# Gated convolution mixer, then a routed top-two mixture-of-experts feed-forward layer

A Trainium2 kernel in raw Bass, and a series of changes to it. Each change is traced through the code, then its result is given.

The kernel normalises 1024 rows and 16 meta rows, projects them into five roles per 128-channel group, runs gated convolutions, projects back out and adds the input, then routes each row to two of 32 experts. fp32 operands are split into a high and a low part (`wi_hi`/`wi_lo`, `ring`, `xt_hi`/`xt_lo`), and `three` forms a product of split operands from three matmuls accumulated in a PSUM bank. Expert weights arrive in 12 chunks through two staging areas seen as `raw`, pass through a six-place `ring`, and are consumed slot by slot in a run-time loop whose work ends at `last`. SP issues the plain loads and stores, Pool the gathers and scatters and the low parts of the projection weights, ACT and DVE the other splits and most elementwise work, and PE the transposes and matmuls. The engines are ordered by counting semaphores such as `part_h`, `part_l`, `used`, `hid_done` and `xt_l`.

## The inputs

The reference program's inputs, by name, type and shape:

~~~text
x: float32 [1, 1024, 1024]
meta_tokens: float32 [16, 1024]
norm_mix_g: float32 [1, 1024]
w_in: float32 [1, 1024, 2560]
conf_dw_w: float32 [1, 31, 512]
conf_dw_b: float32 [1, 512]
conf_ln_g: float32 [1, 512]
conf_ln_b: float32 [1, 512]
sc_conv_w: float32 [1, 3, 512]
w_out: float32 [1, 1024, 1024]
norm_ffn_g: float32 [1, 1024]
w_router_group: float32 [1, 1024, 4]
b_router_group: float32 [1, 4]
w_router_expert: float32 [1, 1024, 32]
b_router_expert: float32 [1, 32]
w_exp_gate: float32 [1, 32, 1024, 512]
w_exp_up: float32 [1, 32, 1024, 512]
w_exp_down: float32 [1, 32, 512, 1024]
final_norm_g: float32 [1024]
~~~

## The kernel

This version passes the check below. Parts that the changes do not touch are left out, as marked.

~~~python
import concourse.bass as bass
from concourse import mybir
from concourse.alu_op_type import AluOpType as ALU
ACT = mybir.ActivationFunctionType
AX = mybir.AxisListType
F32 = mybir.dt.float32
F32R = mybir.dt.float32r
I32 = mybir.dt.int32
U32 = mybir.dt.uint32
P = 128
D = 1024
KD = D // P
META = 16
SEQ = 1024
NT = SEQ // P
TG = META + SEQ
CW = 512
NJ = CW // P
TAPS, STAPS = 31, 3
PAD = TAPS - 1 - META
ROLES = 5
GL, UU, CC, VV, BB = range(ROLES)
NX = 4
BLK = [(0, 348), (348, 346), (694, 346)]
NCH = TAPS + 3 + STAPS
CB, LG, LB, SW = TAPS, TAPS + 1, TAPS + 2, TAPS + 3
NG, NEG = 4, 8
NE = NG * NEG
NL = NG + NE
F = 512
KF = F // P
GUC, DNC = 8, 4
NC = GUC + DNC
RING = 6
MAXB = 2 * SEQ // P
MAX_LAST = NE + MAXB - 2
SLOTS = MAX_LAST + 4
EPS = 1e-6
OOB = 4096
class Tally:
    def __init__(self, eng, sem):
        self.eng, self.sem, self.n, self.term = eng, sem, 0, None
    def value(self):
        return self.n if self.term is None else self.term + self.n
    def step(self, ins):
        ins.then_inc(self.sem, 1)
        self.n += 1
        self.eng.wait_ge(self.sem, self.value())
    def loop(self, i, per, first=0):
        self.saved, self.per, self.first = self.n, per, first
        self.term = (i - first) * per if first else i * per
    def end(self, trips):
        assert self.n - self.saved == self.per, (self.n - self.saved, self.per)
        self.n = self.saved + self.per * trips
        self.term = None
def trunk(nc, x, meta, w_in, chan, g_mix, w_out, g_ffn, w_rt, b_rt, w_gate, w_up, w_down, g_fin, out):
    hn_rows = nc.dram_tensor("hn_rows", (SEQ, D), F32).ap()
    y_rows = nc.dram_tensor("y_rows", (2 * SEQ, D), F32).ap()
    R1, R2, R3, R4, ST, SM = 0, 66560, 107520, 140288, 157056, 206208
    base0 = (nc.sbuf_base + 31) // 32 * 32
    def at(name, shape, dt, offset):
        return nc.alloc_sbuf_tensor_at(name, shape, dt, offset=base0 + offset)
    class Bump:
        def __init__(self, start, end):
            self.o, self.end = start, end
        def __call__(self, name, shape, dt=F32):
            n = 4
            for s in shape[1:]:
                n *= s
            t = at(name, shape, dt, self.o)
            self.o += (n + 31) // 32 * 32
            assert self.o <= self.end, (name, self.o, self.end)
            return t
# ... lines 74 to 128 left out
    sel2 = r("sel2", [P, NT, NEG])
    key = r("key", [P, NT, NEG])
    o1 = r("o1", [P, NT, NEG])
    o2 = r("o2", [P, NT, NEG])
    vec = r("vec", [P, 12, NT])
    wk = r("wk", [P, 2, NT])
    wk_hi = r("wk_hi", [P, 2, NT], F32R)
    wk_lo = r("wk_lo", [P, 2, NT], F32R)
    w_inv = r("w_inv", [P, SLOTS])
    dd = r("dd", [P, 2, NT])
    dd_i = r("dd_i", [P, 2, NT], I32)
    sl_i = r("sl_i", [P, 2, NT], I32)
    ro_i = r("ro_i", [P, 2, NT], I32)
    sl_f = r("sl_f", [P, 2, NT])
    ro_f = r("ro_f", [P, 2, NT])
    nblk = r("nblk", [P, NE])
    s_end = r("s_end", [P, NE])
    s_beg = r("s_beg", [P, NE])
    junk = r("junk", [P, NE])
    tab = r("tab", [P, 1])
    raw = at("raw", [P, ST // 4 + NC * D], F32, R1)
    ring = [at(f"ring{i}", [P, 2, D], F32R, R1 + NC * D * 4 + 8 * D * i if i < 2 else R2 + 8 * D * (i - 2)) for i in range(RING)]
    xt_hi = at("xt_hi", [P, KD, P], F32R, R2 + 8 * D * (RING - 2))
    xt_lo = at("xt_lo", [P, KD, P], F32R, R2 + 8 * D * (RING - 2) + D * 4)
    r = Bump(R4, ST)
    ht_hi = r("ht_hi", [P, KF, P], F32R)
    ht_lo = r("ht_lo", [P, KF, P], F32R)
    x_g = r("x_g", [P, D])
    y_sb = r("y_sb", [P, D])
    hid = r("hid", [P, F])
    sil = r("sil", [P, F])
    r = Bump(R1, R3)
    ys = r("ys", [P, NT, 2, D])
    f_sq = r("f_sq", [P, D])
    g_fin_b = at("g_fin_b", [P, D], F32, R2 + 8 * D * (RING - 2))
    stage = at("stage", [P, NC, D], F32, ST)
    r = Bump(SM, SM + 6624)
    ident = r("ident", [P, P])
    ones_cw = r("ones_cw", [P, P])
    chan_sb = r("chan_sb", [P, NJ * NCH])
    logit = r("logit", [P, NT, NL])
    w_rt_sb = r("w_rt_sb", [P, KD, NL])
    b_rt_b = r("b_rt_b", [P, NL])
    stat = r("stat", [P, 3, 32])
    eps = r("eps", [P, 1])
    gidx = r("gidx", [P, SLOTS], I32)
    sidx = r("sidx", [P, SLOTS], I32)
    wgt = r("wgt", [P, SLOTS])
    gidx_cur = r("gidx_cur", [P, 1], I32)
    sidx_cur = r("sidx_cur", [P, 1], I32)
    slot_expert = r("slot_expert", [1, SLOTS], I32)
    slot_even = r("slot_even", [1, SLOTS], I32)
    expert_last = r("expert_last", [1, NE], I32)
    ps = nc.alloc_psum_tensor("ps", [P, 8, 512], F32)
    def sem(name):
        return nc.alloc_semaphore(name)
    param_in = [sem(f"param_in{i}") for i in range(5)]
    g2_in = sem("g2_in")
    g3_in = sem("g3_in")
    x_full = [sem(f"x_full{i}") for i in range(NX)]
    wi_full = [sem(f"wi_full{i}") for i in range(ROLES)]
    wo_full = [sem(f"wo_full{i}") for i in range(KD)]
    xr_full = [sem(f"xr_full{i}") for i in range(2)]
    hn_out = [sem(f"hn_out{i}") for i in range(2)]
    st_full = [sem(f"st_full{i}") for i in range(NC)]
    consts = sem("consts")
    rconsts = sem("rconsts")
# ... lines 196 to 201 left out
    scaled = sem("scaled")
    turned = sem("turned")
    xh_done = sem("xh_done")
    xl_done = sem("xl_done")
    wi_h = sem("wi_h")
    wi_l = sem("wi_l")
    proj = sem("proj")
    ev_act = sem("ev_act")
    ev_dve = sem("ev_dve")
    conv_done = sem("conv_done")
    mean_done = sem("mean_done")
    cent_done = sem("cent_done")
    sq_done = sem("sq_done")
    var_done = sem("var_done")
    std_done = sem("std_done")
    nrm_done = sem("nrm_done")
    silu_done = sem("silu_done")
    wo_h = sem("wo_h")
    wo_l = sem("wo_l")
# ... lines 221 to 233 left out
    ranks = sem("ranks")
    inv_in = sem("inv_in")
    inv_out = sem("inv_out")
    tab_in = sem("tab_in")
    tab_out = sem("tab_out")
    tables = sem("tables")
    part_h = sem("part_h")
    part_l = sem("part_l")
    used = sem("used")
    idx_ok = sem("idx_ok")
    xg_zero = sem("xg_zero")
    gathered = sem("gathered")
    xt_done = sem("xt_done")
    xt_h = sem("xt_h")
    xt_l = sem("xt_l")
    sil_done = sem("sil_done")
    hid_done = sem("hid_done")
    ht_done = sem("ht_done")
    ht_h = sem("ht_h")
# ... lines 253 to 258 left out
    o_done = sem("o_done")
    o_out = [sem(f"o_out{i}") for i in range(2)]
    EV_A, EV_D = 6, 9
    WO_SLOT = [5, 6, 7, 8, 9, 10, 11, 0]
    A0C, BC, FC = 0, 9, 17
    def bank(q, b):
        return ps[:, (3 * q + b) % 8, :]
    def rows(t):
        return mix[:, :, bass.ds(t * P, P)] if not isinstance(t, int) else mix[:, :, t * P:(t + 1) * P]
    def raw_chunk(even, c):
        if isinstance(even, int):
            o = even * (ST // 4) + c * D
            return raw[:, o:o + D]
        return raw[:, bass.ds(even * (ST // 4) + c * D, D)]
    def half(h):
        return slice(512 * h, 512 * h + 512)
    def quarter(q):
        return slice(256 * q, 256 * q + 256)
    def split8(ap):
        return ap.rearrange("p (k c) -> p k c", c=P)
    block_cm = nc.Block()
    block = block_cm.__enter__()
    @block.sync
    def _(sp):
        sp.wait_ge(meta_zero, 1)
        sp.dma_start(x_in[0:META, 0, :], meta).then_inc(x_full[0], 16)
        sp.dma_start(g_mix_b[:], g_mix.partition_broadcast(P)).then_inc(param_in[0], 16)
        for n in range(1, NX):
            sp.dma_start(x_in[:, n, :], x[(n - 1) * P:n * P, :]).then_inc(x_full[n], 16)
        sp.dma_start(stage[:, GL, :], w_in[GL]).then_inc(wi_full[GL], 16)
        for n in range(NX, NT + 1):
            if n == NT:
                sp.dma_start(stage[:, UU, :], w_in[UU]).then_inc(wi_full[UU], 16)
            sp.wait_ge(scaled, n - NX + 1)
            sp.dma_start(x_in[:, n % NX, :], x[(n - 1) * P:n * P, :]).then_inc(x_full[n % NX], 16)
        sp.dma_start(chan_sb[:], chan).then_inc(param_in[1], 16)
        for q in (CC, VV, BB):
            sp.dma_start(stage[:, q, :], w_in[q]).then_inc(wi_full[q], 16)
        for k in range(KD - 1):
            sp.dma_start(stage[:, WO_SLOT[k], :], w_out[k * P:(k + 1) * P, :]).then_inc(wo_full[k], 16)
        sp.dma_start(w_rt_sb[:], w_rt.rearrange("(k p) n -> p k n", p=P)).then_inc(param_in[2], 16)
        sp.dma_start(b_rt_b[:], b_rt.partition_broadcast(P)).then_inc(param_in[3], 16)
        with sp.Fori(0, NJ - 1) as j:
            for q in range(ROLES):
                sp.wait_ge(wi_l, ROLES * j + q + 1)
                sp.dma_start(stage[:, q, :], w_in[bass.ds(ROLES * j + ROLES + q, 1)].rearrange("a p n -> (a p) n")).then_inc(wi_full[q], 16)
        sp.wait_ge(wi_l, ROLES * NJ)
        sp.dma_start(stage[:, WO_SLOT[7], :], w_out[7 * P:8 * P, :]).then_inc(wo_full[7], 16)
        sp.wait_ge(proj, NJ * ROLES * 3)
        sp.dma_start(g_ffn_b[:], g_ffn.partition_broadcast(P)).then_inc(g2_in, 16)
        for t in range(2):
            sp.dma_start(x_res[:, t, :], x[t * P:(t + 1) * P, :]).then_inc(xr_full[t], 16)
        def load_chunk(e, c, even):
            if c < GUC:
                src, k, q = (w_up if c % 2 else w_gate), KD, c // 2
            else:
                src, k, q = w_down, KF, c - GUC
            if isinstance(e, int):
                ap = src[e].rearrange("(p k) f -> p (k f)", k=k)
            else:
                ap = src[bass.ds(e, 1)].rearrange("a (p k) f -> (a p) (k f)", k=k)
            if not isinstance(e, int) or e:
                sp.wait_ge(st_full[c], e * 16)
            sp.dma_start(raw_chunk(even, c), ap[:, q * D:(q + 1) * D]).then_inc(st_full[c], 16)
        sp.wait_ge(wo_l, KD)
        for c in range(NC):
            load_chunk(0, c, 1)
        with sp.Fori(0, 3) as i:
            for par in range(2):
                sp.wait_ge(hn_done, 2 * i + par + 1)
                sp.dma_start(hn_rows[bass.ds((2 * i + par) * P, P), :], hn[:, par, :]).then_inc(hn_out[par], 16)
                sp.dma_start(x_res[:, par, :], x[bass.ds((2 * i + par + 2) * P, P), :]).then_inc(xr_full[par], 16)
        for t in (6, 7):
            sp.wait_ge(hn_done, t + 1)
            sp.dma_start(hn_rows[t * P:(t + 1) * P, :], hn[:, t % 2, :]).then_inc(hn_out[t % 2], 16)
        sp.wait_ge(op_done, NT)
        for c in range(NC):
            load_chunk(1, c, 0)
        sp.wait_ge(tables, 1)
        def last_slot(e):
            return sp.value_load(expert_last[0:1, bass.ds(e, 1)] if not isinstance(e, int) else expert_last[0:1, e:e + 1],
                                 min_val=0, max_val=MAX_LAST)
        def load_gate_up(e, even):
            slot = last_slot(e - 2)
            for c in range(GUC):
                sp.wait_ge(part_l, slot * NC + c + 1)
                load_chunk(e, c, even)
        def load_down(e, even):
            slot = last_slot(e - 2)
            for c in range(GUC, NC):
                sp.wait_ge(part_l, slot * NC + NC + c + 1)
                load_chunk(e, c, even)
        load_gate_up(2, 1)
        with sp.Fori(0, (NE - 4) // 2) as i:
            load_gate_up(2 * i + 3, 0)
            load_down(2 * i + 2, 1)
            load_gate_up(2 * i + 4, 1)
            load_down(2 * i + 3, 0)
        load_gate_up(NE - 1, 0)
        load_down(NE - 2, 1)
        load_down(NE - 1, 0)
        last = sp.value_load(expert_last[0:1, NE - 1:NE], min_val=NE - 1, max_val=MAX_LAST)
        sp.wait_ge(xt_l, last + 2)
        sp.wait_ge(used, last * NC + GUC - DNC)
        sp.dma_start(g_fin_b[:], g_fin.partition_broadcast(P)).then_inc(g3_in, 16)
        sp.wait_ge(y_out, last * 16 + 16)
        for t in range(NT):
            for k in range(2):
                sp.dma_start(ys[:, t, k, :], y_rows[k * SEQ + t * P:k * SEQ + (t + 1) * P, :]).then_inc(ys_full[t], 16)
        for t in range(NT):
            sp.wait_ge(o_done, t + 1)
# ... lines 370 to 373 left out
    def _(pool):
# ... lines 375 to 379 left out
        nc.gpsimd.memset(ones_cw[:], 1.0 / CW).then_inc(consts, 1)
        def wi_low(q, count):
            pool.wait_ge(wi_h, count)
            nc.gpsimd.tensor_tensor(wi_lo[:, q, :], stage[:, q, :], wi_hi[:, q, :].bitcast(F32), ALU.subtract).then_inc(wi_l, 1)
        with pool.Fori(0, NJ) as j:
            for q in range(ROLES):
                wi_low(q, ROLES * j + q + 1)
        for k in range(KD):
            pool.wait_ge(wo_h, k + 1)
            nc.gpsimd.tensor_tensor(wo_lo[:, k, :], stage[:, WO_SLOT[k], :], wo_hi[:, k, :].bitcast(F32),
                                    ALU.subtract).then_inc(wo_l, 1)
        pool.wait_ge(var_done, 2)
        own.step(nc.gpsimd.memset(ones[:], 1.0))
# ... lines 393 to 410 left out
        def column(table, g):
            return table[:, g:g + 1] if isinstance(g, int) else table[:, bass.ds(g, 1)]
        def gather(g, copies):
            if not isinstance(g, int) or g:
                pool.wait_ge(xt_done, g)
            nc.gpsimd.tensor_copy(gidx_cur[:], column(gidx, g)).then_inc(idx_ok, 1)
            pool.wait_ge(idx_ok, copies)
            nc.gpsimd.indirect_dma_start(out=x_g[:], out_offset=None, in_=hn_rows,
                                         in_offset=bass.IndirectOffsetOnAxis(ap=gidx_cur[:, 0:1].bitcast(U32), axis=0),
                                         bounds_check=g + SEQ - 1, oob_is_err=False).then_inc(gathered, 16)
        def scatter(g, copies):
            if not isinstance(g, int) or g:
                pool.wait_ge(y_out, g * 16)
            nc.gpsimd.tensor_copy(sidx_cur[:], column(sidx, g)).then_inc(idx_ok, 1)
            pool.wait_ge(idx_ok, copies)
            pool.wait_ge(y_ev, g + 1)
            nc.gpsimd.indirect_dma_start(out=y_rows,
                                         out_offset=bass.IndirectOffsetOnAxis(ap=sidx_cur[:, 0:1].bitcast(U32), axis=0),
                                         in_=y_sb[:], in_offset=None,
                                         bounds_check=g + 2 * SEQ - 1, oob_is_err=False).then_inc(y_out, 16)
        for g in range(3):
            gather(g, g + 1)
# ... lines 433 to 442 left out
    def _(act):
        own = Tally(act, act_own)
        act.wait_ge(eps_ok, 1)
        def mean_root(src, junk_out, column, done):
            ssq = stat[:, 0, bass.ds(column, 1)] if not isinstance(column, int) else stat[:, 0, column:column + 1]
            rt = stat[:, 1, bass.ds(column, 1)] if not isinstance(column, int) else stat[:, 1, column:column + 1]
            own.step(nc.scalar.activation(junk_out, src, ACT.Square, accum_out=ssq))
            nc.scalar.activation(rt, ssq, ACT.Sqrt, bias=eps[:], scale=1.0 / D).then_inc(done, 1)
        def a0_root(n, buf, full):
            act.wait_ge(x_full[buf], full)
            mean_root(x_in[:, buf, :], x_sq[:], n, root)
        def a0_hi(n, par, t0, w):
            act.wait_ge(turned, n + 1)
            for b in range(2):
                o = xn_hi[:, 4 * b:4 * b + 4, t0:t0 + w] if isinstance(t0, int) else xn_hi[:, 4 * b:4 * b + 4, bass.ds(t0, w)]
                ins = nc.scalar.copy(o, split8(ps[:, 4 + 2 * par + b, :])[:, :, 0:w])
            ins.then_inc(xh_done, 1)
        def wi_split(q, full):
            act.wait_ge(wi_full[q], full)
            nc.scalar.copy(wi_hi[:, q, :], stage[:, q, :]).then_inc(wi_h, 1)
        a0_root(0, 0, 16)
        a0_root(1, 1, 16)
# ... lines 465 to 473 left out
        def body_a(j, split_next):
            for b, (t0, n) in enumerate(BLK):
                act.wait_ge(proj, 15 * j + b + 1)
                nc.scalar.activation(sig[:, t0:t0 + n], bank(GL, b)[:, 0:n], ACT.Sigmoid).then_inc(ev_act, 1)
            if split_next:
                wi_split(GL, 16 * j + 32)
                act.wait_ge(proj, 15 * j + 6)
                wi_split(UU, 16 * j + 32)
            for b, (t0, n) in enumerate(BLK):
                act.wait_ge(proj, 15 * j + 6 + b + 1)
                nc.scalar.copy(c_sb[:, t0:t0 + n], bank(CC, b)[:, 0:n]).then_inc(ev_act, 1)
            if split_next:
                wi_split(CC, 16 * j + 32)
                act.wait_ge(proj, 15 * j + 12)
                wi_split(VV, 16 * j + 32)
                act.wait_ge(proj, 15 * j + 15)
                wi_split(BB, 16 * j + 32)
        with act.Fori(0, NJ - 1) as j:
            body_a(j, True)
        body_a(NJ - 1, False)
        act.wait_ge(proj, NJ * 15)
        for k in range(KD):
            act.wait_ge(wo_full[k], 16)
            nc.scalar.copy(wo_hi[:, k, :], stage[:, WO_SLOT[k], :]).then_inc(wo_h, 1)
        def m_split(t, par):
            if not isinstance(t, int) or t >= 2:
                act.wait_ge(op_done, t - 1)
            nc.scalar.copy(m_hi[:, par], rows(t)).then_inc(mh_done, 1)
        def squares(h):
            for j in range(NJ):
                act.wait_ge(cent_done, h * NJ + j + 1)
                nc.scalar.activation(sq[:, h, j, :], mix[:, j, half(h)], ACT.Square).then_inc(sq_done, 1)
        def deviation(h):
            act.wait_ge(var_done, h + 1)
            nc.scalar.activation(std[:, h, :], ps[:, 6 + h, :], ACT.Sqrt, bias=eps[:]).then_inc(std_done, 1)
        def ln_silu(q):
            act.wait_ge(nrm_done, q + 1)
            for j in range(NJ):
                c = j * NCH
                ins = nc.scalar.activation(mix[:, j, quarter(q)], mix[:, j, quarter(q)], ACT.Silu,
                                           bias=chan_sb[:, c + LB:c + LB + 1], scale=chan_sb[:, c + LG:c + LG + 1])
            ins.then_inc(silu_done, 1)
            act.wait_ge(silu_done, q + 1)
# ... lines 517 to 526 left out
        def b_root(t):
            act.wait_ge(h_done, t + 1)
            mean_root(rows(t), split8(b_sq[:]), t + BC, hroot)
        def hnt_copy(t):
            act.wait_ge(hturned, t + 1)
            for b in range(2):
                ins = nc.scalar.copy(hn_t[:, 4 * b:4 * b + 4, :], split8(ps[:, 4 + b, :]))
            ins.then_inc(hnt_done, 1)
        b_root(0)
        with act.Fori(0, 3) as i:
            own.loop(i, 2)
            for k in range(2):
                m_split(2 * i + 2 + k, k)
                hnt_copy(2 * i + k)
                b_root(2 * i + 1 + k)
            own.end(3)
        hnt_copy(6)
        b_root(7)
        hnt_copy(7)
        act.wait_ge(exp_in, 1)
        nc.scalar.activation(g_ex[:], g_sh[:], ACT.Exp).then_inc(exp_out, 1)
        act.wait_ge(exp_in, 2)
        nc.scalar.activation(vec[:, 5, :], vec[:, 4, :], ACT.Exp).then_inc(exp_out, 1)
        def split(n, place, c, e, even):
            if not isinstance(n, int) or n >= RING:
                act.wait_ge(used, n - RING + 1)
            act.wait_ge(st_full[c], e * 16 + 16)
            nc.scalar.copy(ring[place % RING][:, 0, :], raw_chunk(even, c)).then_inc(part_h, 1)
        def xt_copy(count):
            act.wait_ge(xt_done, count)
            for b in range(2):
                ins = nc.scalar.copy(xt_hi[:, 4 * b:4 * b + 4, :], ps[:, 4 + b, :].rearrange("p (k c) -> p k c", c=P))
            ins.then_inc(xt_h, 1)
        def ht_copy(s):
            act.wait_ge(ht_done, s + 1)
            nc.scalar.copy(ht_hi[:], ps[:, 6, :].rearrange("p (k c) -> p k c", c=P)).then_inc(ht_h, 1)
        def y_copy(s, count, copies):
            act.wait_ge(used, count)
            act.wait_ge(idx_ok, copies)
            for n in range(2):
                ins = nc.scalar.activation(y_sb[:, 512 * n:512 * n + 512], ps[:, 2 + n, :], ACT.Copy,
                                           scale=wgt[:, bass.ds(s, 1)])
            ins.then_inc(y_ev, 1)
        act.wait_ge(op_done, NT)
# ... lines 571 to 574 left out
        def expert_of(g):
            e, even = (t[0:1, bass.ds(g, 1)] if not isinstance(g, int) else t[0:1, g:g + 1] for t in (slot_expert, slot_even))
            return act.value_load(e, min_val=0, max_val=NE - 1), act.value_load(even, min_val=0, max_val=1)
        xt_copy(1)
        for c in range(2, GUC):
            split(c, c, c, 0, 1)
        act.wait_ge(used, GUC)
        nc.scalar.activation(sil[:], ps[:, 0, :], ACT.Silu).then_inc(sil_done, 1)
        xt_copy(2)
# ... lines 584 to 586 left out
        with act.Fori(0, MAX_LAST + 1) as s:
            with act.If(s < last):
                now, before, after = expert_of(s + 1), expert_of(s), expert_of(s + 2)
                n = s * NC + GUC
                for c in range(2, GUC):
                    if c == 6:
                        ht_copy(s)
                    split(n + c, 2 + c, c, *now)
                act.wait_ge(used, n + GUC)
                nc.scalar.activation(sil[:], ps[:, 0, :], ACT.Silu).then_inc(sil_done, 1)
                xt_copy(s + 3)
# ... lines 598 to 618 left out
    def _(dve):
# ... lines 620 to 624 left out
        def a0_scale(n):
            dve.wait_ge(root, n + 1)
            own.step(v.reciprocal(stat[:, 2, n:n + 1], stat[:, 1, n:n + 1]))
            v.scalar_tensor_tensor(out=x_sc[:, n % 2, :], in0=x_in[:, n % NX, :], scalar=stat[:, 2, n:n + 1], in1=g_mix_b[:],
                                   op0=ALU.mult, op1=ALU.mult).then_inc(scaled, 1)
        def a0_lo(n, t0, w):
            dve.wait_ge(xh_done, n + 1)
            for b in range(2):
                hi, lo = (a[:, 4 * b:4 * b + 4, t0:t0 + w] for a in (xn_hi, xn_lo))
                ins = v.tensor_tensor(lo, split8(ps[:, 4 + 2 * (n % 2) + b, :])[:, :, 0:w], hi.bitcast(F32), ALU.subtract)
            ins.then_inc(xl_done, 1)
        dve.wait_ge(param_in[0], 16)
        a0_scale(0)
# ... lines 638 to 643 left out
        dve.wait_ge(param_in[1], 16)
        def body_a(j, first, second):
            def const(k):
                return chan_sb[:, bass.ds(j * NCH + k, 1)] if not isinstance(j, int) else chan_sb[:, j * NCH + k:j * NCH + k + 1]
            def line(off):
                if isinstance(j, int):
                    return mix[:, off + j, :]
                return mix[:, bass.ds(j + off, 1), :].rearrange("p a t -> p (a t)")
# ... lines 652 to 664 left out
            for b, (t0, n) in enumerate(BLK):
                dve.wait_ge(ev_act, EV_A * (j + 1) + b + 1)
                dve.wait_ge(proj, 15 * j + 3 + b + 1)
                v.tensor_tensor(a_buf[:, PAD + t0:PAD + t0 + n], bank(UU, b)[:, 0:n], sig[:, t0:t0 + n],
                                ALU.mult).then_inc(ev_dve, 1)
            dve.wait_ge(ev_dve, EV_D * (j + 1) + 3)
            taps(0, first)
            for b, (t0, n) in enumerate(BLK):
                dve.wait_ge(ev_act, EV_A * (j + 1) + 3 + b + 1)
                dve.wait_ge(proj, 15 * j + 9 + b + 1)
                v.tensor_tensor(cv[:, t0:t0 + n], bank(VV, b)[:, 0:n], c_sb[:, t0:t0 + n], ALU.mult).then_inc(ev_dve, 1)
            dve.wait_ge(ev_dve, EV_D * (j + 1) + 6)
            s = line(NJ)
# ... lines 678 to 684 left out
            for b, (t0, n) in enumerate(BLK):
                dve.wait_ge(proj, 15 * j + 12 + b + 1)
                skip = META if b == 0 else 0
                o = t0 + skip - META
# ... lines 689 to 699 left out
        def center(h):
            dve.wait_ge(mean_done, h + 1)
            for j in range(NJ):
                v.tensor_tensor(mix[:, j, half(h)], mix[:, j, half(h)], ps[:, 4 + h, :], ALU.subtract).then_inc(cent_done, 1)
        def normalise(q):
            h, part_ = q // 2, slice(256 * (q % 2), 256 * (q % 2) + 256)
            dve.wait_ge(std_done, h + 1)
            own.step(v.reciprocal(rstd[:, h, part_], std[:, h, part_]))
            dve.wait_ge(sq_done, NJ * (h + 1))
            for j in range(NJ):
                ins = v.tensor_tensor(mix[:, j, quarter(q)], mix[:, j, quarter(q)], rstd[:, h, part_], ALU.mult)
            ins.then_inc(nrm_done, 1)
            dve.wait_ge(nrm_done, q + 1)
# ... lines 713 to 716 left out
        def m_low(t, par):
            dve.wait_ge(mh_done, t + 1)
            v.tensor_tensor(m_lo[:, par], rows(t), m_hi[:, par].bitcast(F32), ALU.subtract).then_inc(ml_done, 1)
        def h_rows(t, par, full):
            dve.wait_ge(xr_full[par], full)
            dve.wait_ge(op_done, t + 1)
            hs = rows(t)
            for b in range(2):
                ins = v.tensor_tensor(hs[:, 4 * b:4 * b + 4, :], split8(ps[:, 2 * par + b, :]),
                                      split8(x_res[:, par, 512 * b:512 * b + 512]), ALU.add)
            ins.then_inc(h_done, 1)
        def hn_rows_of(t, par, stored):
            col = (lambda k: stat[:, k, bass.ds(t + BC, 1)]) if not isinstance(t, int) else (lambda k: stat[:, k, BC + t:BC + t + 1])
            dve.wait_ge(hroot, t + 1)
            if stored is not None:
                dve.wait_ge(hn_out[par], stored)
            own.step(v.reciprocal(col(2), col(1)))
            v.scalar_tensor_tensor(out=hn[:, par, :], in0=rows(t), scalar=col(2), in1=g_ffn_b[:],
                                   op0=ALU.mult, op1=ALU.mult).then_inc(hn_done, 1)
        def logits(t, par):
            dve.wait_ge(rt_done, t + 1)
            o = logit[:, bass.ds(t, 1), :].rearrange("p a n -> p (a n)") if not isinstance(t, int) else logit[:, t, :]
            v.tensor_tensor(o, ps[:, 6 + par, 0:NL], b_rt_b[:], ALU.add).then_inc(lg_done, 1)
# ... lines 740 to 771 left out
        lg_e = logit[:, :, NG:NL].rearrange("p t (g e) -> p t g e", g=NG)
        def spread(ap, n):
            return ap.unsqueeze(2).broadcast_to([P, ap.shape[1], n])
        def over_tiles(ap, n=NT):
            return ap.unsqueeze(1).broadcast_to([P, n, ap.shape[1]])
        m_g, m_1, m_2, k_m, diff, q_e, g_sum, g_top, den, r_den = (vec[:, k, :] for k in range(10))
        step(v.tensor_reduce(m_g, lg_g, AX.X, ALU.max))
        v.tensor_tensor(g_sh[:], lg_g, spread(m_g, NG), ALU.subtract).then_inc(exp_in, 1)
        def first_max(src, top, n, keybuf, onehot):
            step(v.tensor_tensor(keybuf, src, spread(top, n), ALU.is_equal))
            step(v.tensor_tensor(keybuf, keybuf, over_tiles(rev[:, NEG - n:NEG]), ALU.mult))
            step(v.tensor_reduce(k_m, keybuf, AX.X, ALU.max))
            step(v.tensor_tensor(onehot, keybuf, spread(k_m, n), ALU.is_equal))
# ... lines 785 to 791 left out
        step(v.tensor_reduce(m_2, sel2[:], AX.X, ALU.max))
        v.tensor_tensor(diff, m_2, m_1, ALU.subtract).then_inc(exp_in, 1)
        first_max(sel2[:], m_2, NEG, key[:], o2[:])
        for a, o in ((a1, o1), (a2, o2)):
# ... lines 796 to 823 left out
        for k in range(2):
            a = slice(k * NT, k * NT + NT)
            v.tensor_tensor(one_r[:, a, :], over_tiles(iota_r[:]), spread(ro_f[:, k, :], P), ALU.is_equal).then_inc(inv_in, 1)
            v.tensor_tensor(one_s[:, a, :], over_tiles(iota_s[:]), spread(sl_f[:, k, :], SLOTS), ALU.is_equal).then_inc(inv_in, 1)
            dve.wait_ge(inv_in, 5 * k + 2)
            for i, value in enumerate((asg_id[:], wk_hi[:].bitcast(F32), wk_lo[:].bitcast(F32))):
                v.tensor_tensor(val_s[:, a, i, :], one_s[:, a, :], spread(value[:, k, :], SLOTS), ALU.mult).then_inc(inv_in, 1)
        step(v.tensor_scalar(junk[:], s_end[:], part[:], 0.0, ALU.is_le, ALU.add, accum_out=tab[:, 0:1]))
        v.tensor_scalar(tab[:, 0:1], tab[:, 0:1], float(NE - 1), None, ALU.min).then_inc(tab_in, 1)
        step(v.tensor_scalar(expert_last[:], s_end[0:1, :], -1.0, None, ALU.add))
        dve.wait_ge(inv_out, 1)
        step(v.tensor_scalar(sidx[:], ps[:, 6, 0:SLOTS], float(OOB), None, ALU.add))
        step(v.tensor_scalar(gidx[:], sidx[:], OOB + SEQ - 1, None, ALU.bitwise_and))
        step(v.tensor_copy(w_inv[:], ps[:, 6, SLOTS:2 * SLOTS]))
        step(v.tensor_tensor(wgt[:], ps[:, 6, 2 * SLOTS:3 * SLOTS], w_inv[:], ALU.add))
        dve.wait_ge(tab_out, 1)
        step(v.tensor_copy(slot_expert[:], ps[0:1, 5, 0:SLOTS]))
        v.tensor_scalar(slot_even[:], slot_expert[:], 1, 1, ALU.bitwise_and, ALU.bitwise_xor).then_inc(tables, 1)
        def low(n, place, c, even, inc=1):
            dve.wait_ge(part_h, n + 1)
            r_ = ring[place % RING]
            v.tensor_tensor(r_[:, 1, :], raw_chunk(even, c), r_[:, 0, :].bitcast(F32), ALU.subtract).then_inc(part_l, inc)
        def xt_low(count):
            dve.wait_ge(xt_h, count)
            for b in range(2):
                ins = v.tensor_tensor(xt_lo[:, 4 * b:4 * b + 4, :], split8(ps[:, 4 + b, :]),
                                      xt_hi[:, 4 * b:4 * b + 4, :].bitcast(F32), ALU.subtract)
            ins.then_inc(xt_l, 1)
        def ht_low(s):
            dve.wait_ge(ht_h, s + 1)
            v.tensor_tensor(ht_lo[:], split8(ps[:, 6, :]), ht_hi[:].bitcast(F32), ALU.subtract).then_inc(ht_l, 1)
        dve.wait_ge(tables, 1)
        last = dve.value_load(expert_last[0:1, NE - 1:NE], min_val=NE - 1, max_val=MAX_LAST)
        def even_of(g):
            return dve.value_load(slot_even[0:1, bass.ds(g, 1)], min_val=0, max_val=1)
        def hidden(g):
            dve.wait_ge(sil_done, g + 1)
            v.tensor_tensor(hid[:], ps[:, 1, :], sil[:], ALU.mult).then_inc(hid_done, 1)
        low(0, 0, 0, 1)
        low(1, 1, 1, 1)
        xt_low(1)
        for c in range(2, GUC):
            low(c, c, c, 1, 1 + DNC if c == GUC - 1 else 1)
        hidden(0)
        xt_low(2)
        with dve.Fori(0, MAX_LAST + 1) as s:
            with dve.If(s < last):
                now, before = even_of(s + 1), even_of(s)
                n = s * NC + GUC
                for c in range(GUC):
                    if c == 6:
                        ht_low(s)
                    low(n + c, 2 + c, c, now)
                hidden(s + 1)
                xt_low(s + 3)
                for c in range(GUC, NC):
                    low(n + c, 2 + c, c, before)
            with dve.Else():
                with dve.If(s < last + 1):
                    for c in range(DNC):
                        if c == 2:
                            ht_low(s)
                        low(s * NC + GUC + c, 2 + c, GUC + c, 0)
        def f_out(t):
            dve.wait_ge(froot, t + 1)
            step(v.reciprocal(stat[:, 2, FC + t:FC + t + 1], stat[:, 1, FC + t:FC + t + 1]))
            v.scalar_tensor_tensor(out=ys[:, t, 1, :], in0=ys[:, t, 0, :], scalar=stat[:, 2, FC + t:FC + t + 1],
                                   in1=g_fin_b[:], op0=ALU.mult, op1=ALU.mult).then_inc(o_done, 1)
        dve.wait_ge(g3_in, 16)
        for t in range(NT):
            dve.wait_ge(ys_full[t], 32)
            step(v.tensor_tensor(split8(ys[:, t, 0, :]), rows(t), split8(ys[:, t, 0, :]), ALU.add))
            v.tensor_tensor(ys[:, t, 0, :], ys[:, t, 0, :], ys[:, t, 1, :], ALU.add).then_inc(z_done, 1)
# ... lines 897 to 901 left out
    def _(pe):
        mm = nc.tensor.matmul
        def three(o, s_hi, s_lo, m_hi_, m_lo_, start, stop):
            mm(o, s_hi, m_hi_, start=start, stop=False)
            mm(o, s_hi, m_lo_, start=False, stop=False)
            return mm(o, s_lo, m_hi_, start=False, stop=stop)
        pe.wait_ge(consts, 2)
        def turn(src, banks, step_k):
            for k in range(KD):
                ins = nc.tensor.transpose(ps[:, banks + k // 4, (k % 4) * P:(k % 4 + 1) * P],
                                          src[:, k:D:KD] if step_k else src[:, k * P:(k + 1) * P], ident[:])
            return ins
        def a0_turn(n, half):
            pe.wait_ge(scaled, n + 1)
            if not isinstance(n, int) or n >= 2:
                pe.wait_ge(xl_done, n - 1)
            turn(x_sc[:, half, :], 4 + 2 * half, False).then_inc(turned, 1)
        def taken(j, n):
            q, b = n % 15 // 3, n % 3
            turn_ = j + 1 if n >= 0 else j
            if q in (GL, CC):
                pe.wait_ge(ev_act, EV_A * turn_ + (3 if q == CC else 0) + b + 1)
            else:
                pe.wait_ge(ev_dve, EV_D * turn_ + {UU: 0, VV: 3, BB: 6}[q] + b + 1)
        def project(j, q, b):
            t0, n = BLK[b]
            if b == 0:
                pe.wait_ge(wi_l, ROLES * j + q + 1)
            i = 3 * q + b
            if i >= 8:
                taken(j, i - 8)
            elif not isinstance(j, int) or j:
                taken(j, (7 if i == 7 else i + 8) - 15)
            for k in range(KD):
                ins = three(bank(q, b)[:, 0:n], wi_hi[:, q, k * P:(k + 1) * P], wi_lo[:, q, k * P:(k + 1) * P],
                            xn_hi[:, k, t0:t0 + n], xn_lo[:, k, t0:t0 + n], k == 0, k == KD - 1)
            ins.then_inc(proj, 1)
        for n in range(NT + 1):
            a0_turn(n, n % 2)
            for b, (t0, w) in enumerate(BLK[:-1]):
                if n == -(-(t0 + w - META) // P) + 1:
                    pe.wait_ge(xl_done, n)
                    project(0, GL, b)
        pe.wait_ge(xl_done, NT + 1)
        project(0, GL, 2)
        with pe.Fori(0, NJ - 1) as j:
            for q in (UU, CC, VV, BB):
                for b in range(3):
                    project(j, q, b)
            for b in range(3):
                project(j + 1, GL, b)
        for q in (UU, CC, VV, BB):
            for b in range(3):
                project(NJ - 1, q, b)
        pe.wait_ge(ev_dve, EV_D * NJ + 9)
        for j in range(NJ):
# ... lines 958 to 967 left out
        def out_proj(t, par):
            pe.wait_ge(ml_done, t + 1)
            if not isinstance(t, int) or t >= 2:
                pe.wait_ge(h_done, t - 1)
            for b in range(2):
                for k in range(KD):
                    ins = three(ps[:, 2 * par + b, :], m_hi[:, par, k, :], m_lo[:, par, k, :],
                                wo_hi[:, k, 512 * b:512 * b + 512], wo_lo[:, k, 512 * b:512 * b + 512], k == 0, k == KD - 1)
            ins.then_inc(op_done, 1)
        def turn_h(t, par):
            pe.wait_ge(hn_done, t + 1)
            if not isinstance(t, int) or t >= 1:
                pe.wait_ge(hnt_done, t)
            turn(hn[:, par, :], 4, False).then_inc(hturned, 1)
        def router(t, par):
            pe.wait_ge(hnt_done, t + 1)
            for k in range(KD):
                ins = mm(ps[:, 6 + par, 0:NL], hn_t[:, k, :], w_rt_sb[:, k, :], start=k == 0, stop=k == KD - 1)
            ins.then_inc(rt_done, 1)
# ... lines 987 to 1015 left out
        mm(ps[0:1, 5, 0:P], tab[:], ident[:], start=True, stop=True).then_inc(tab_out, 1)
        def turn_x(count):
            pe.wait_ge(gathered, count * 16)
            turn(x_g[:], 4, True).then_inc(xt_done, 1)
        def turn_hid(s):
            pe.wait_ge(hid_done, s + 1)
            for k in range(KF):
                ins = nc.tensor.transpose(ps[:, 6, k * P:(k + 1) * P], hid[:, k:F:KF], ident[:])
            ins.then_inc(ht_done, 1)
        def gate_up(g, place, middle):
            pe.wait_ge(xt_l, g + 1)
            if middle is not None:
                pe.wait_ge(hid_done, middle + 1)
            for c in range(GUC):
                pe.wait_ge(part_l, g * NC + c + 1)
                r_ = ring[(place + c) % RING]
                for kk in range(2):
# ... lines 1033 to 1037 left out
                if c == 3 and middle is not None:
                    turn_hid(middle)
        def down(s, count, place):
            pe.wait_ge(ht_l, s + 1)
            for c in range(DNC):
                pe.wait_ge(part_l, count + c + 1)
                r_ = ring[(place + c) % RING]
                for n in range(2):
                    cols = slice(512 * n, 512 * n + 512)
                    ins = three(ps[:, 2 + n, :], ht_hi[:, c, :], ht_lo[:, c, :], r_[:, 0, cols], r_[:, 1, cols],
                                c == 0, c == DNC - 1)
                ins.then_inc(used, 1)
# ... lines 1050 to 1065 left out
def kernel(x, meta_tokens, norm_mix_g, w_in, conf_dw_w, conf_dw_b, conf_ln_g, conf_ln_b, sc_conv_w, w_out, norm_ffn_g,
# ... lines 1067 to 1087 left out
    args = [nc.dram_tensor(f"in_{k}", v.shape, mybir.dt.from_np(v.dtype), kind="ExternalInput").ap()
            for k, v in arrays.items()]
    args.append(nc.dram_tensor("out_0", (SEQ, D), F32, kind="ExternalOutput").ap())
# ... lines 1091 to 1094 left out
~~~

## The check

Each version is built for the chip and then run in the instruction-level simulator with its race detector on. The run must end, and the outputs must be finite and agree with the reference within bounds. A version can fail by a data race (a PSUM bank conflict among them), a semaphore race, a deadlock, NaN or inf, wrong values, a read of memory that it has not written, or a refusal by the build. The simulator fills memory that was never written with NaN and refuses most reads of bytes that still belong to an earlier tile.

## Change 1, to the kernel above

~~~diff
--- before.py
+++ after.py
@@ -881,9 +881,8 @@
             with dve.Else():
                 with dve.If(s < last + 1):
                     for c in range(DNC):
-                        if c == 2:
-                            ht_low(s)
                         low(s * NC + GUC + c, 2 + c, GUC + c, 0)
+                    ht_low(s)
         def f_out(t):
             dve.wait_ge(froot, t + 1)
             step(v.reciprocal(stat[:, 2, FC + t:FC + t + 1], stat[:, 1, FC + t:FC + t + 1]))
@@ -923,25 +922,27 @@
                 pe.wait_ge(ev_act, EV_A * turn_ + (3 if q == CC else 0) + b + 1)
             else:
                 pe.wait_ge(ev_dve, EV_D * turn_ + {UU: 0, VV: 3, BB: 6}[q] + b + 1)
-        def project(j, q, b):
+        def project(j, q, b, ks=range(KD)):
             t0, n = BLK[b]
-            if b == 0:
+            if b == 0 and ks[0] == 0:
                 pe.wait_ge(wi_l, ROLES * j + q + 1)
             i = 3 * q + b
             if i >= 8:
                 taken(j, i - 8)
             elif not isinstance(j, int) or j:
                 taken(j, (7 if i == 7 else i + 8) - 15)
-            for k in range(KD):
+            for k in ks:
                 ins = three(bank(q, b)[:, 0:n], wi_hi[:, q, k * P:(k + 1) * P], wi_lo[:, q, k * P:(k + 1) * P],
                             xn_hi[:, k, t0:t0 + n], xn_lo[:, k, t0:t0 + n], k == 0, k == KD - 1)
-            ins.then_inc(proj, 1)
+            if ks[-1] == KD - 1:
+                ins.then_inc(proj, 1)
+        EARLY = {5: (0, range(0, 4)), 6: (0, range(4, 8)), 7: (1, range(0, 4)), 8: (1, range(4, 8))}
         for n in range(NT + 1):
             a0_turn(n, n % 2)
-            for b, (t0, w) in enumerate(BLK[:-1]):
-                if n == -(-(t0 + w - META) // P) + 1:
-                    pe.wait_ge(xl_done, n)
-                    project(0, GL, b)
+            if n in EARLY:
+                b, ks = EARLY[n]
+                pe.wait_ge(xl_done, -(-(BLK[b][0] + BLK[b][1] - META) // P) + 1)
+                project(0, GL, b, ks)
         pe.wait_ge(xl_done, NT + 1)
         project(0, GL, 2)
         with pe.Fori(0, NJ - 1) as j:
~~~

The change moves `ht_low(s)` behind the four `low` calls in the DVE's last-slot branch, and splits the first two `GL` projections of `project` into two `k` halves, each issued after a turn of its own. Two things are to be checked: whether no `low` ahead of `ht_low(s)` waits on work that needs `ht_l`, and whether each split sum stays intact in its bank, with `xl_done` covering its columns.

In the branch `dve.If(s < last + 1)` the four `low` calls carry `n` from 12s+8 to 12s+11. Each waits on `part_h`, which `split` raises after `act.wait_ge(used, n - RING + 1)`, so `used` at 12s+3 to 12s+6. The down chunks of slot s are uses 12s+9 to 12s+12, and `pe.wait_ge(ht_l, s + 1)` heads `down`, holding back only those. No `low` needs the moved call. `ht_low(s)` waits on `ht_h`, which traces back to `hid_done` at s+1, raised a DVE trip earlier.

`EARLY` puts block 0 behind turns 5 and 6, block 1 behind 7 and 8. Their sums lie in banks 0 and 1, while `turn` writes banks 4 to 7. The Trainium skill's PSUM page says `first_mm` clears bits only in its own 2 KiB bank, so the turn between halves harms nothing. `start` falls only at `k` 0, and `proj` rises once per block. `xl_done` at 4 covers 16+3·128=400 columns against 348, and at 7 covers 784 against 694.

Verdict: it passes the check.

Result: the version passed the check.

## Change 2, to the kernel above

~~~diff
--- before.py
+++ after.py
@@ -868,16 +868,17 @@
         xt_low(2)
         with dve.Fori(0, MAX_LAST + 1) as s:
             with dve.If(s < last):
-                now, before = even_of(s + 1), even_of(s)
+                now = even_of(s + 1)
                 n = s * NC + GUC
                 for c in range(GUC):
                     if c == 6:
                         ht_low(s)
                     low(n + c, 2 + c, c, now)
+                before = even_of(s)
+                for c in range(GUC, NC):
+                    low(n + c, 2 + c, c, before)
                 hidden(s + 1)
                 xt_low(s + 3)
-                for c in range(GUC, NC):
-                    low(n + c, 2 + c, c, before)
             with dve.Else():
                 with dve.If(s < last + 1):
                     for c in range(DNC):
~~~

The change makes the DVE run the down-chunk `low` calls before `hidden(s + 1)` and `xt_low(s + 3)`, and loads `before` only after the gate and up chunks. Two things are to be checked: whether every `part_h` those `low` calls await can arrive without `hid_done` for `s + 1` or `xt_l` for `s + 3`, and whether `sil`, `ps[:, 1, :]` and banks 4 and 5 stay unchanged until read.

With `n` = 12s+8, the down calls await `part_h` from n+9 to n+12. Their `split` calls ask for `used` from n+3 to n+6, while ACT has already passed `act.wait_ge(used, n + GUC)` before its Silu. Those uses belong to `gate_up(s+1)`, which needs `xt_l` at s+2 and `hid_done` at s+1, both raised a trip earlier, or before the loop at s = 0. The loads behind `st_full` wait on `part_l`, whose `low` order is unchanged, and on the earlier load of the same chunk. `xt_copy(s + 3)` needs `turn_x`, which waits on `gathered`. The later counts, `hid_done` s+2 and `xt_l` s+3, are asked for by `gate_up(s+2)`. So the down calls need neither moved step.

`sil` is rewritten by the next trip's Silu, after all uses of `gate_up(s+2)`, and that call opens by waiting for `hid_done` at s+2. The same wait keeps bank 1 until `hidden(s + 1)` has read it. For banks 4 and 5 the guard is `pe.wait_ge(xt_l, g + 1)`, which counts finished `xt_low` calls wherever they stand in the trip. `slot_even` is complete before `tables`, so loading `before` later returns the same value.

Verdict: it passes the check.

Result: the version passed the check.

## Change 3, to the kernel above

~~~diff
--- before.py
+++ after.py
@@ -146,6 +146,7 @@
     s_beg = r("s_beg", [P, NE])
     junk = r("junk", [P, NE])
     tab = r("tab", [P, 1])
+    stage_odd = at("stage_odd", [P, NC, D], F32, R1)
     raw = at("raw", [P, ST // 4 + NC * D], F32, R1)
     ring = [at(f"ring{i}", [P, 2, D], F32R, R1 + NC * D * 4 + 8 * D * i if i < 2 else R2 + 8 * D * (i - 2)) for i in range(RING)]
     xt_hi = at("xt_hi", [P, KD, P], F32R, R2 + 8 * D * (RING - 2))
@@ -265,11 +266,6 @@
         return ps[:, (3 * q + b) % 8, :]
     def rows(t):
         return mix[:, :, bass.ds(t * P, P)] if not isinstance(t, int) else mix[:, :, t * P:(t + 1) * P]
-    def raw_chunk(even, c):
-        if isinstance(even, int):
-            o = even * (ST // 4) + c * D
-            return raw[:, o:o + D]
-        return raw[:, bass.ds(even * (ST // 4) + c * D, D)]
     def half(h):
         return slice(512 * h, 512 * h + 512)
     def quarter(q):
@@ -308,7 +304,7 @@
         sp.dma_start(g_ffn_b[:], g_ffn.partition_broadcast(P)).then_inc(g2_in, 16)
         for t in range(2):
             sp.dma_start(x_res[:, t, :], x[t * P:(t + 1) * P, :]).then_inc(xr_full[t], 16)
-        def load_chunk(e, c, even):
+        def load_chunk(e, c, place):
             if c < GUC:
                 src, k, q = (w_up if c % 2 else w_gate), KD, c // 2
             else:
@@ -319,10 +315,10 @@
                 ap = src[bass.ds(e, 1)].rearrange("a (p k) f -> (a p) (k f)", k=k)
             if not isinstance(e, int) or e:
                 sp.wait_ge(st_full[c], e * 16)
-            sp.dma_start(raw_chunk(even, c), ap[:, q * D:(q + 1) * D]).then_inc(st_full[c], 16)
+            sp.dma_start(place[:, c, :], ap[:, q * D:(q + 1) * D]).then_inc(st_full[c], 16)
         sp.wait_ge(wo_l, KD)
         for c in range(NC):
-            load_chunk(0, c, 1)
+            load_chunk(0, c, stage)
         with sp.Fori(0, 3) as i:
             for par in range(2):
                 sp.wait_ge(hn_done, 2 * i + par + 1)
@@ -333,30 +329,30 @@
             sp.dma_start(hn_rows[t * P:(t + 1) * P, :], hn[:, t % 2, :]).then_inc(hn_out[t % 2], 16)
         sp.wait_ge(op_done, NT)
         for c in range(NC):
-            load_chunk(1, c, 0)
+            load_chunk(1, c, stage_odd)
         sp.wait_ge(tables, 1)
         def last_slot(e):
             return sp.value_load(expert_last[0:1, bass.ds(e, 1)] if not isinstance(e, int) else expert_last[0:1, e:e + 1],
                                  min_val=0, max_val=MAX_LAST)
-        def load_gate_up(e, even):
+        def load_gate_up(e, place):
             slot = last_slot(e - 2)
             for c in range(GUC):
                 sp.wait_ge(part_l, slot * NC + c + 1)
-                load_chunk(e, c, even)
-        def load_down(e, even):
+                load_chunk(e, c, place)
+        def load_down(e, place):
             slot = last_slot(e - 2)
             for c in range(GUC, NC):
                 sp.wait_ge(part_l, slot * NC + NC + c + 1)
-                load_chunk(e, c, even)
-        load_gate_up(2, 1)
+                load_chunk(e, c, place)
+        load_gate_up(2, stage)
         with sp.Fori(0, (NE - 4) // 2) as i:
-            load_gate_up(2 * i + 3, 0)
-            load_down(2 * i + 2, 1)
-            load_gate_up(2 * i + 4, 1)
-            load_down(2 * i + 3, 0)
-        load_gate_up(NE - 1, 0)
-        load_down(NE - 2, 1)
-        load_down(NE - 1, 0)
+            load_gate_up(2 * i + 3, stage_odd)
+            load_down(2 * i + 2, stage)
+            load_gate_up(2 * i + 4, stage)
+            load_down(2 * i + 3, stage_odd)
+        load_gate_up(NE - 1, stage_odd)
+        load_down(NE - 2, stage)
+        load_down(NE - 1, stage_odd)
         last = sp.value_load(expert_last[0:1, NE - 1:NE], min_val=NE - 1, max_val=MAX_LAST)
         sp.wait_ge(xt_l, last + 2)
         sp.wait_ge(used, last * NC + GUC - DNC)
@@ -547,11 +543,15 @@
         nc.scalar.activation(g_ex[:], g_sh[:], ACT.Exp).then_inc(exp_out, 1)
         act.wait_ge(exp_in, 2)
         nc.scalar.activation(vec[:, 5, :], vec[:, 4, :], ACT.Exp).then_inc(exp_out, 1)
+        def source(even, c):
+            if isinstance(even, int):
+                return (stage if even else stage_odd)[:, c, :]
+            return raw[:, bass.ds(even * (ST // 4) + c * D, D)]
         def split(n, place, c, e, even):
             if not isinstance(n, int) or n >= RING:
                 act.wait_ge(used, n - RING + 1)
             act.wait_ge(st_full[c], e * 16 + 16)
-            nc.scalar.copy(ring[place % RING][:, 0, :], raw_chunk(even, c)).then_inc(part_h, 1)
+            nc.scalar.copy(ring[place % RING][:, 0, :], source(even, c)).then_inc(part_h, 1)
         def xt_copy(count):
             act.wait_ge(xt_done, count)
             for b in range(2):
@@ -839,10 +839,14 @@
         dve.wait_ge(tab_out, 1)
         step(v.tensor_copy(slot_expert[:], ps[0:1, 5, 0:SLOTS]))
         v.tensor_scalar(slot_even[:], slot_expert[:], 1, 1, ALU.bitwise_and, ALU.bitwise_xor).then_inc(tables, 1)
+        def source(even, c):
+            if isinstance(even, int):
+                return (stage if even else stage_odd)[:, c, :]
+            return raw[:, bass.ds(even * (ST // 4) + c * D, D)]
         def low(n, place, c, even, inc=1):
             dve.wait_ge(part_h, n + 1)
             r_ = ring[place % RING]
-            v.tensor_tensor(r_[:, 1, :], raw_chunk(even, c), r_[:, 0, :].bitcast(F32), ALU.subtract).then_inc(part_l, inc)
+            v.tensor_tensor(r_[:, 1, :], source(even, c), r_[:, 0, :].bitcast(F32), ALU.subtract).then_inc(part_l, inc)
         def xt_low(count):
             dve.wait_ge(xt_h, count)
             for b in range(2):
~~~

The change removes `raw_chunk`, loads expert chunks through `stage` and a new `stage_odd`, and reads them through a `source` helper that keeps `raw` for run-time parity. Two things are to be checked: whether `stage`, `stage_odd` and `raw` name the same bytes for each chunk and parity, with accesses ordered across the names, and whether every caller of `raw_chunk` has been replaced with the matching buffer.

`stage_odd` starts at `R1` and `stage` at `ST`, with chunk c 4096·c bytes on. `raw` starts at `R1`; its element `even * (ST // 4) + c * D` is byte 4096·c for parity 0 and 157056+4096·c for parity 1. The three names therefore meet on the same bytes, and `st_full[c]` still orders each load ahead of its `split`, with `part_h` ordering `low` behind that.

`raw_chunk` served `load_chunk`, `split` and `low`. The loads now pass `stage` where they passed 1 and `stage_odd` where they passed 0, and constant parities in `source` pick likewise, so each caller has its matching buffer.

What remains is the name that owns the bytes. `load_chunk` now writes only through `stage` or `stage_odd`. In the slot loop, `now` comes from `value_load`, so `isinstance(even, int)` is false and `source` returns a slice of `raw`. For expert 1 the parity is 0, and that slice lies on bytes last written as `stage_odd`. The check refuses most reads of bytes that still belong to an earlier tile, this copy's among them, so such a read of `raw` stops the run. A chip would read the right weights; only the simulator's rule is broken.

Verdict: it reads memory that it has not written, or goes out of bounds.

Result: the version read memory that it had not written, or went out of bounds.

~~~text
RuntimeError: Attempt to read data for sbuf tensor raw_119 (id: 76) accessed memory that's potentially conflicting with
  - stage_odd_118 (line 62, 
~~~
